# A change to a kernel

A Trainium2 kernel in raw Bass for eight cores. Each change is traced through the code before it is run; then its result is given, and at the end why.

## The inputs

From the reference program:

~~~python
D_MODEL = 1024
BATCH = 8
SEQ = 2048
DEPTH = 1
DEC_BATCH = 128
DEC_SEQ = 1
PAST_LEN = 16384
PAGE_SIZE = 128
POOL_WINDOWS = (2, 4, 8, 16)
N_POOL_GROUPS = len(POOL_WINDOWS)
POOL_WIDTH = D_MODEL // 2
POOL_GROUP = POOL_WIDTH // N_POOL_GROUPS
POOL_STATE = max(POOL_WINDOWS) - 1
GMLP_WIDTH = D_MODEL // 2
N_GMLP_GROUPS = 4
GMLP_GROUP = GMLP_WIDTH // N_GMLP_GROUPS
CHUNK = 128
D_FF = -(-8 * D_MODEL // (3 * 256)) * 256
IN_WIDTH = POOL_WIDTH + 2 * GMLP_WIDTH + 2 * D_MODEL
EPS = 1e-6
kernel_name = "pool_gmlp_gated_hybrid_step"
def setup_inputs(seed: int = 0) -> dict:
    key = jax.random.key(seed)
    ks = jax.random.split(key, 20)
    f32 = jnp.float32
    def nrm(k, shape, scale):
        return jax.random.normal(k, shape, f32) * scale
    def gain(k, shape):
        return 1.0 + 0.02 * jax.random.normal(k, shape, f32)
    return {
        "x_prompt": nrm(ks[0], (BATCH, SEQ, D_MODEL), 1.0),
        "x_sample": nrm(ks[1], (DEC_BATCH, DEC_SEQ, D_MODEL), 1.0),
        "state_pool": nrm(ks[2], (DEPTH, DEC_BATCH, POOL_STATE, POOL_WIDTH), 1.0),
        "w_in": nrm(ks[3], (DEPTH, D_MODEL, IN_WIDTH), D_MODEL ** -0.5),
        "g_mix": gain(ks[4], (DEPTH, D_MODEL)),
        "w_pool": nrm(ks[5], (DEPTH, N_POOL_GROUPS, POOL_GROUP, POOL_GROUP), POOL_GROUP ** -0.5),
        "s_pool": gain(ks[6], (DEPTH, POOL_WIDTH)),
        "w_s": nrm(ks[7], (DEPTH, N_GMLP_GROUPS, CHUNK, CHUNK), CHUNK ** -0.5),
        "b_s": gain(ks[8], (DEPTH, N_GMLP_GROUPS, CHUNK)),
        "g_v": gain(ks[9], (DEPTH, GMLP_WIDTH)),
        "w_pool_out": nrm(ks[10], (DEPTH, POOL_WIDTH, D_MODEL), POOL_WIDTH ** -0.5),
        "w_gmlp_out": nrm(ks[11], (DEPTH, GMLP_WIDTH, D_MODEL), GMLP_WIDTH ** -0.5),
        "w_out": nrm(ks[12], (DEPTH, D_MODEL, D_MODEL), D_MODEL ** -0.5),
        "g_ffn": gain(ks[13], (DEPTH, D_MODEL)),
        "w_gate": nrm(ks[14], (DEPTH, D_MODEL, D_FF), D_MODEL ** -0.5),
        "w_up": nrm(ks[15], (DEPTH, D_MODEL, D_FF), D_MODEL ** -0.5),
        "w_down": nrm(ks[16], (DEPTH, D_FF, D_MODEL), D_FF ** -0.5),
        "g_final": gain(ks[17], (D_MODEL,)),
    }
~~~

## The kernel

This version passes the check below. Parts that the changes do not touch are left out, as marked.

~~~python
import numpy as np
from contextlib import ExitStack
import concourse.bass as bass
import concourse.mybir as mybir
from concourse.bass_utils import run_bass_kernel_spmd
F32 = mybir.dt.float32
BF16 = mybir.dt.bfloat16
AF = mybir.ActivationFunctionType
ALU = mybir.AluOpType
D = 1024
DFF = 2816
NF = DFF // 128
SEQ = 2048
NSMP = 16
NCORES = 8
TPS = 1024
NSUP = SEQ // TPS
TW = TPS + NSMP
EPS = 1e-6
# ... lines 20 to 41 left out
class Prog:
    def __init__(self):
        self.streams = {e: [] for e in ENGS}
        self.seq = {e: 0 for e in ENGS}
        self.waited = {e: {} for e in ENGS}
# ... lines 47 to 77 left out
    def op(self, eng, fn, reads=(), writes=()):
        waits = self._deps(eng, reads, writes)
        self.seq[eng] += 1
        sk = 'E_' + eng
        tok = (sk, self.seq[eng], eng)
        self._commit(tok, reads, writes)
        self.streams[eng].append((waits, fn, sk, 1))
        return tok
    def dma(self, q, fn, sk, reads=(), writes=()):
        waits = self._deps(q, reads, writes)
        self.dcnt[sk] = self.dcnt.get(sk, 0) + 16
        tok = (sk, self.dcnt[sk], None)
        self._commit(tok, reads, writes)
        self.streams[q].append((waits, fn, sk, 16))
        return tok
    def wait_all(self, eng, sks):
        waits = [(sk, self.dcnt[sk]) for sk in sks if self.dcnt.get(sk, 0) > 0]
        self.streams[eng].append((waits, None, None, 0))
# ... lines 96 to 99 left out
    def run(self, eng, e, sems):
        for (waits, fn, sk, inc) in self.streams[eng]:
# ... lines 102 to 106 left out
            ins.then_inc(sems[sk], inc)
def build_nc():
# ... lines 109 to 117 left out
    rows = din("rows", [1, 2048])
# ... lines 119 to 132 left out
    nvs = dout("nvs", [NSMP, 512])
    st3 = st.rearrange("(b k) c -> b k c", k=15)
    es = ExitStack()
    with es:
# ... lines 137 to 141 left out
        hT = sb("hT", [128, 8, TW], BF16)
# ... lines 143 to 146 left out
        t1 = shr[:, 0:16 + TPS]
        t2 = shr[:, 16 + TPS:2 * (16 + TPS)]
# ... lines 149 to 158 left out
        gv_rep = sb("gv_rep", [128, 512], F32)
        ident_f = sb("ident_f", [128, 128], F32)
        ident_b = sb("ident_b", [128, 128], BF16)
# ... lines 162 to 174 left out
        mhalf = sb("mhalf", [128, 1], F32)
        NCOL = 96
        ss = sb("ss", [128, NCOL], F32)
        ms = sb("ms", [128, NCOL], F32)
        rs = sb("rs", [128, NCOL], F32)
# ... lines 180 to 184 left out
        junk = sb("junk", [128, 2, D], BF16)
        ftmp = sb("ftmp", [128, 2, 512], F32)
        gab = shr[:, 0:2048].rearrange("p (a b c) -> p a b c", a=2, b=2)
        vout = sb("vout", [16, 512], F32)
# ... lines 189 to 192 left out
        vtok = ovl[:, o:o + 9 * 512].rearrange("p (n c) -> p n c", n=9); o += 9 * 512
        sgT = ovl[:, o:o + 4 * TW].rearrange("p (g t) -> p g t", g=4); o += 4 * TW
        mergedT = ovl[:, o:o + 8 * TW].rearrange("p (g t) -> p g t", g=8); o += 8 * TW
        assert o <= 22880
        vg = ovl[:, 8 * TW + 9 * 512:8 * TW + 9 * 512 + 8 * 1024].bitcast(F32).rearrange("p (n c) -> p n c", n=8)
        actT = ovl[:, 0:NF * TW].rearrange("p (f t) -> p f t", f=NF)
        PS = [ps("ps%d" % i, [128, 512], F32) for i in range(NBANK)]
        PSB = [p[:, :].bitcast(BF16).rearrange("p (k t) -> p k t", k=8) for p in PS]
        P = Prog()
        state = {'bank': 0, 'col': 0, 'hb': 0, 'yo': 0, 'ft': 0, 'ga': 0, 'cp': 0, 'jk': 0, 'yb': 0}
        held = set()
        def bank():
            while True:
                b = state['bank']
                state['bank'] = (b + 1) % NBANK
                if b not in held:
                    return b
        def newcol():
            c = state['col']
            state['col'] += 1
            assert c < NCOL
            return c
        def nxt(key, n):
            v = state[key]
            state[key] = (v + 1) % n
            return v
# ... lines 219 to 231 left out
        def ring_issue(j, after=()):
# ... lines 233 to 235 left out
            dst = ring[:, slot, 0:ne].rearrange("p (c e) -> p c e", e=pc)
# ... lines 237 to 241 left out
        def ring_issue_halves(j, after=()):
            slot = j % NSLOT
            off, ne = blocks[j]
            for h_ in range(2):
                dst = ring[:, slot, h_ * (ne // 2):(h_ + 1) * (ne // 2)]
# ... lines 247 to 262 left out
        def cdma(q, dst, src, res, noncontig=False, own=None):
            def fn(e, dst=dst, src=src):
                if noncontig:
                    with nc.allow_non_contiguous_dma(reason="tiny constant"):
                        return e.dma_start(out=dst, in_=src)
                return e.dma_start(out=dst, in_=src)
# ... lines 269 to 274 left out
        def xload(sidx, slot, after=()):
# ... lines 276 to 284 left out
        for slot in range(2, 8):
# ... lines 286 to 311 left out
        def mm_group(out, lhs_fn, rhs_fn, n):
            def fn(e):
                ins = None
                for i in range(n):
                    ins = e.matmul(out=out, lhsT=lhs_fn(i), rhs=rhs_fn(i), start=(i == 0), stop=(i == n - 1))
                return ins
            return fn
        def mm_quads(b, lhs_fn, rhs_fn, n):
            def fn(e):
                ins = None
                for i in range(n):
                    j = i % 4
                    ins = e.matmul(out=PS[b][32 * j:32 * j + NSMP, :], lhsT=lhs_fn(i), rhs=rhs_fn(i),
                                   start=(i < 4), stop=(i >= n - 4), tile_position=(0, 32 * j))
                return ins
            return fn
        def add_quads(b, dst, dst_res, first):
            for j in range(4):
                src = PS[b][32 * j:32 * j + NSMP, :]
                if j == 0 and first:
                    P.op('dve', lambda e, src=src: e.tensor_copy(out=dst, in_=src), writes=[dst_res, ('ps', b)])
                else:
                    P.op('dve', lambda e, src=src: e.tensor_tensor(out=dst, in0=dst, in1=src, op=ALU.add),
                         reads=[dst_res], writes=[dst_res, ('ps', b)])
        def rstd_stages(src_ap, R, width, src_res, ms_eng='dve'):
            k = newcol()
            def st_sq():
                ji = nxt('jk', 2)
                P.op('act', lambda e: e.activation(out=junk[:R, ji, 0:width], in_=src_ap, func=AF.Square,
                                                   accum_out=ss[:R, k:k + 1]),
# ... lines 342 to 356 left out
        def norm_stages(slot, R, col0, grep, gres, by_dma=False, src=None, src_res=None, copy_eng='act'):
# ... lines 358 to 361 left out
            def st_h():
                hi = nxt('hb', 3)
# ... lines 364 to 368 left out
            def st_tr():
                hi = box['hi']
                dst = hT[:, :, col0:col0 + R]
# ... lines 372 to 376 left out
                def trf(e):
                    ins = None
                    for kc in range(8):
                        ins = e.transpose(out=PSB[b][:, kc, :R], in_=hb[:R, hi, kc * 128:(kc + 1) * 128],
                                          identity=ident_b[:R, :R])
# ... lines 382 to 408 left out
        def hT_res(tl):
            r = []
            for t in tl:
                r += [('hT', t, 0), ('hT', t, 1)]
            return r
        def ws_prep():
            wb_ = bank()
            def ws_tr(e):
                ins = None
                for g in range(4):
                    ins = e.transpose(out=PSB[wb_][:, g, :], in_=ws_nat[:, g, :], identity=ident_b[:, :])
# ... lines 420 to 447 left out
        for s in range(NSUP):
            tts = [(i, 128, i * 128) for i in range(8)]
# ... lines 450 to 456 left out
            cj, cslot, cres_ = ring_next()
            wv = slot_view(cslot, 0, 8, 512)
            def c_tile(slot, R, col0, wv=wv, cres_=cres_, after_mm=None, split=False):
                b = bank()
                P.op('pe', mm_group(PS[b][:R, :],
                                    lambda i, col0=col0, R=R: hT[:, i, col0:col0 + R],
                                    lambda i, wv=wv: wv[:, i, :], 8),
                     reads=cres_ + hT_res([slot]), writes=[('ps', b)])
                src, src_w = PS[b][:R, :], [('ps', b)]
                if after_mm is not None:
                    held.add(b)
                    after_mm()
                    held.discard(b)
                fi = nxt('ft', 2)
                k, v_sq, v_rs = rstd_stages(ftmp[:R, fi, :], R, 512, [('ftmp', fi)], ms_eng=('pool' if s == 0 else 'dve'))
                def v_gelu():
                    P.op('act', lambda e: e.activation(out=ftmp[:R, fi, :], in_=src, func=AF.Gelu_apprx_tanh),
                         reads=[], writes=[('ftmp', fi)] + src_w)
                    v_sq()
                def v_out():
                    if slot < 8:
                        P.op('dve', lambda e: e.scalar_tensor_tensor(
                            out=vtok[:R, slot, :], in0=ftmp[:R, fi, :], scalar=rs[:R, k:k + 1], in1=gv_rep[:R, :],
                            op0=ALU.mult, op1=ALU.mult),
                             reads=[('ftmp', fi), ('rs', k), 'gv'], writes=[('vtok', slot, g_) for g_ in range(4)])
                    else:
                        P.op('dve', lambda e: e.scalar_tensor_tensor(
                            out=vout[:R, :], in0=ftmp[:R, fi, :], scalar=rs[:R, k:k + 1], in1=gv_rep[:R, :],
                            op0=ALU.mult, op1=ALU.mult),
                             reads=[('ftmp', fi), ('rs', k), 'gv'], writes=['vout'])
                        P.op('dve', lambda e: e.tensor_copy(out=vtok[:R, slot, :], in_=vout[:R, :]),
                             reads=['vout'], writes=[('vtok', slot, g_) for g_ in range(4)])
                        P.dma('sp', lambda e: e.dma_start(out=nvs[:, :], in_=vout[:NSMP, :]), 'omisc', reads=['vout'])
                if split:
                    return v_gelu, v_rs, v_out
# ... lines 492 to 576 stand in the diff
                        warm(12)
# ... lines 578 to 595 stand in the diff
                        v_rs(lo_, lo_ + 3)
                        for t_ in range(lo_, lo_ + 3):
                            v_out(t_)
# ... lines 599 to 605 stand in the diff
            bj, bslot, bres = ring_next()
            wv = slot_view(bslot, 0, 8, 512)
            deferred_ops = []
            small_ops = []
            npp_pending = []
            mid_ops = []
            for g in range(4):
                w = 2 ** (g + 1)
                ai = g % 2
                abres = [('ab', ai, k_) for k_ in ('h', 0, 1, 2)]
                if s == 0:
                    P.op('pool', lambda e, ai=ai: e.memset(AB[:, ai, 0:16], 0.0), writes=[('ab', ai, 'h')])
                else:
                    P.op('pool', lambda e, ai=ai, g=g: e.tensor_copy(out=AB[:, ai, 0:16], in_=halo[:, g, :]),
                         reads=[('halo', g)], writes=[('ab', ai, 'h')])
                for ci, (c0, W, tl) in enumerate(nts):
                    b = bank()
                    P.op('pe', mm_group(PS[b][:, :W],
# ... lines 624 to 629 stand in the diff
                         reads=[], writes=[('ab', ai, ci), ('ps', b)])
                    if Wp < W:
# ... lines 632 to 639 stand in the diff
                    def OP(*a_, small=False, **k_):
                        if defer:
                            fn_ = lambda: P.op(*a_, **k_)
                            deferred_ops.append(fn_)
                            if small:
                                small_ops.append(fn_)
                        else:
                            P.op(*a_, **k_)
                    L = TPS
                    A = AB[:, ai, :]
                    OP('dve', lambda e, A=A: e.tensor_tensor(out=t1[:, 1:16 + L], in0=A[:, 1:16 + L],
                                                               in1=A[:, 0:15 + L], op=ALU.add),
                         reads=abres, writes=['t1'])
                    if g >= 1:
                        OP('dve', lambda e: e.tensor_tensor(out=t2[:, 3:16 + L], in0=t1[:, 3:16 + L],
                                                              in1=t1[:, 1:14 + L], op=ALU.add),
                             reads=['t1'], writes=['t2'])
                    if g >= 2:
                        OP('dve', lambda e: e.tensor_tensor(out=t1[:, 7:16 + L], in0=t2[:, 7:16 + L],
                                                              in1=t2[:, 3:12 + L], op=ALU.add),
                             reads=['t2'], writes=['t1'])
                    if g >= 3:
                        OP('dve', lambda e: e.tensor_tensor(out=t2[:, 15:16 + L], in0=t1[:, 15:16 + L],
                                                              in1=t1[:, 7:8 + L], op=ALU.add),
                             reads=['t1'], writes=['t2'])
                    wsum = t1 if g in (0, 2) else t2
                    wres = 't1' if g in (0, 2) else 't2'
                    OP('dve', lambda e, wsum=wsum, A=A, g=g, w=w: e.scalar_tensor_tensor(
                        out=pooled[:, g, 0:L], in0=wsum[:, 16:16 + L], scalar=1.0 / w, in1=A[:, 16:16 + L],
                        op0=ALU.mult, op1=ALU.subtract),
                         reads=[wres] + abres, writes=[('pooled', g)])
                    if s == 0:
                        OP('dve', lambda e, wsum=wsum, g=g: e.tensor_tensor(
                            out=tmp16[:, :], in0=wsum[:, 16:32], in1=invcnt[:, g, :], op=ALU.mult),
# ... lines 674 to 680 left out
                    else:
                        def npp_ops(A=A, g=g, abres=abres):
                            b = bank()
                            P.op('pe', lambda e: e.transpose(out=PS[b][:15, 0:128], in_=A[:, L + 1:L + 16],
                                                             identity=ident_f[:, :]),
# ... lines 686 to 694 left out
                    if s == 0:
                        def smp_ops(g=g, w=w):
                            b = bank()
                            P.op('pe', mm_group(PS[b][:, 0:NSMP],
# ... lines 699 to 701 left out
                            P.op('dve', lambda e: e.scalar_tensor_tensor(
                                out=pooled[:, g, TPS:TW], in0=aTs[:, g, :], scalar=(1.0 / w - 1.0),
                                in1=PS[b][:, 0:NSMP], op0=ALU.mult, op1=ALU.add),
                                 reads=[('aTs', g)], writes=[('pooled', g, 's'), ('ps', b)])
                        mid_ops.append(smp_ops)
                if g == 3:
                    for _ in range(3):
                        deferred_ops.pop(0)()
                pool_chain(defer=(g >= 2))
            while npp_pending:
                npp_pending.pop(0)()
            ring_release(bj)
            if s == 0:
                def atr_ops():
                    b = bank()
                    def atr(e):
                        ins = None
                        for g in range(4):
                            ins = e.transpose(out=PS[b][:NSMP, g * 128:(g + 1) * 128], in_=aTs[:, g, :],
                                              identity=ident_f[:, :])
                        return ins
                    P.op('pe', atr, reads=[('aTs', g) for g in range(4)] + ['ident_f'], writes=[('ps', b)])
                    P.op('act', lambda e: e.activation(out=npsbuf[:NSMP, :], in_=PS[b][:NSMP, :], func=AF.Copy),
                         reads=[], writes=[('ybuf', 2), ('ps', b)])
                    P.dma('sp', lambda e: e.dma_start(out=nps[:, 14, :], in_=npsbuf[:NSMP, :]), 'omisc',
                          reads=[('ybuf', 2)])
                mid_ops.append(atr_ops)
            dj, dslot, dres = ring_next()
            wv = slot_view(dslot, 0, 8, 512)
# ... lines 731 to 742 stand in the diff
                            scalar1=w00rep[:NSMP, g:g + 1], scalar2=b0rep[:NSMP, g:g + 1],
                            op0=ALU.mult, op1=ALU.add),
                             reads=[('vtok', 8, g), 'w00'], writes=[('ftmp', 1)])
                    P.op('dve', lambda e: e.tensor_tensor(out=vtok[:NSMP, 8, :], in0=ftmp[:NSMP, 0, :],
                                                          in1=ftmp[:NSMP, 1, :], op=ALU.mult),
                         reads=[('ftmp', 0), ('ftmp', 1)], writes=[('vtok', 8, g) for g in range(4)])
                    return
                P.op('pe', mm_group(PS[b][:, :], lambda i: hT[:, i, col0:col0 + 128], lambda i: wv[:, i, :], 8),
                     reads=dres + hT_res([slot]), writes=[('ps', b)])
                P.op('act', lambda e: e.activation(out=vg[:, slot, :], in_=PS[b][:, :], func=AF.Gelu_apprx_tanh),
                     writes=[('vg', slot), ('ps', b)])
            def sg_turn(slot, R, col0):
                P.dma('sp', lambda e: e.dma_start_transpose(out=sgT[:, :, col0:col0 + R], in_=vtok[:R, slot, :]),
                      'sg%d' % slot, reads=[('vtok', slot, g) for g in range(4)], writes=[('sgT', slot)])
            def spat(lo, hi, g):
                n_t = hi - lo
                b = bank()
                P.op('pe', lambda e: e.matmul(
                    out=PS[b][:, 0:n_t * 128].rearrange("p (j c) -> p j c", j=n_t), lhsT=wsT[:, g, :],
                    rhs=vtok[:, lo:hi, g * 128:(g + 1) * 128], start=True, stop=True),
                     reads=[('vtok', t, g) for t in range(lo, hi)] + [('wsT', g)], writes=[('ps', b)])
                P.op('dve', lambda e: e.scalar_tensor_tensor(
                    out=vtok[:, lo:hi, g * 128:(g + 1) * 128],
                    in0=PS[b][:, 0:n_t * 128].rearrange("p (j c) -> p j c", j=n_t),
                    scalar=bsc[:, g:g + 1], in1=vg[:, lo:hi, g * 128:(g + 1) * 128],
                    op0=ALU.add, op1=ALU.mult),
                     reads=[('vg', t) for t in range(lo, hi)] + ['bsc'],
# ... lines 770 to 780 stand in the diff
                                                                  in_=ybuf[:, 2, g_ * 128:(g_ + 1) * 128],
                                                                  func=AF.Copy, scale=spT[:, g_:g_ + 1]),
# ... lines 783 to 789 stand in the diff
                    deferred_ops.pop(0)()
                    while deferred_ops and deferred_ops[0] in small_ops:
                        deferred_ops.pop(0)()
            while sp_q:
# ... lines 794 to 804 stand in the diff
                mid_ops.pop(0)()
            ring_release(dj)
            if s == NSUP - 1:
                P.dma('sp', lambda e: e.dma_start(out=npp[:, :], in_=nppbuf[:15, :]), 'omisc',
                      reads=[('nppbuf', g) for g in range(4)])
            for q in range(4):
                ej, eslot, eres = ring_next()
                fj, fslot, fres = ring_next()
                gaw = slot_view(eslot, 0, 8, 256)
                gbw = slot_view(eslot, 2048, 8, 256)
                pow_ = slot_view(fslot, 0, 4, 256)
                gow = slot_view(fslot, 1024 if s == 0 else 0, 4, 256)
                for dl in range(2):
                    d = 2 * q + dl
# ... lines 819 to 832 stand in the diff
                                def mpo_mm(e, bM=bM, h_=h_, pow_=pow_):
                                    ins = None
                                    for j_ in range(2):
                                        ins = e.matmul(out=PS[bM][:, j_ * 256:(j_ + 1) * 256],
                                                       lhsT=wpool_b[:, 2 * h_ + j_, :], rhs=pow_[:, 2 * h_ + j_, :],
                                                       start=True, stop=True)
                                    return ins
                                P.op('pe', mpo_mm, reads=fres + [('wpool', 2 * h_), ('wpool', 2 * h_ + 1)],
                                     writes=[('ps', bM)])
                                P.op('act', lambda e, bM=bM, h_=h_, q=q: e.activation(
# ... lines 843 to 848 stand in the diff
                             reads=eres + hT_res(tl), writes=[('ps', bB)])
                        P.op('act', lambda e, bB=bB, gi=gi, W=W: e.activation(
                            out=gab[:, gi, 1, :W], in_=PS[bB][:, :W], func=AF.Sigmoid),
                             reads=[], writes=[('gab', gi, 1), ('ps', bB)])
                        def q_part(bQ=bQ, gi=gi, c0=c0, W=W, dl=dl, gow=gow, tl=tl, fres=fres):
                            P.op('pe', mm_group(PS[bQ][:, :W],
                                                lambda i, dl=dl, gow=gow: gow[:, i, dl * 128:(dl + 1) * 128],
                                                lambda i, c0=c0, W=W: sgT[:, i, c0:c0 + W], 4),
                                 reads=fres + [('sgT', t_) for t_ in tl], writes=[('ps', bQ)])
                            P.op('dve', lambda e, bQ=bQ, gi=gi, W=W: e.tensor_tensor(
                                out=gab[:, gi, 1, :W], in0=gab[:, gi, 1, :W], in1=PS[bQ][:, :W], op=ALU.mult),
                                 reads=[('gab', gi, 1)], writes=[('gab', gi, 1), ('ps', bQ)])
                        def p_part(bP=bP, gi=gi, c0=c0, W=W, d=d, q=q):
                            P.op('pe', mm_group(PS[bP][:, :W],
                                                lambda i, d=d: mpo[:, i, d * 128:(d + 1) * 128],
                                                lambda i, c0=c0, W=W: pooled[:, i, c0:c0 + W], 4),
                                 reads=[('mpo', q, h_) for h_ in range(2)] + [('pooled', gg) for gg in range(4)]
                                 + ([('pooled', gg, 's') for gg in range(4)] if c0 + W > TPS else []), writes=[('ps', bP)])
                            P.op('dve', lambda e, bP=bP, gi=gi, W=W: e.tensor_tensor(
                                out=gab[:, gi, 0, :W], in0=gab[:, gi, 0, :W], in1=PS[bP][:, :W], op=ALU.mult),
                                 reads=[('gab', gi, 0)], writes=[('gab', gi, 0), ('ps', bP)])
                        if s == 0 and dl == 0 and c0 == 0:
                            q_part()
# ... lines 872 to 877 stand in the diff
                             reads=[('gab', gi, 0), ('gab', gi, 1)],
                             writes=[('mergedT', d, c0)] + [('vg', t_) for t_ in range(9)])
                        if s > 0 and carry['late']:
                            carry['late'].pop(0)()
                ring_release(ej)
                ring_release(fj)
                if s == 0 and q == 0:
                    late_sp_consts()
            def h_mm(gw, uw, hres, fl, c0, W, tl):
                bG = bank(); bU = bank()
                P.op('pe', mm_group(PS[bG][:, :W],
                                    lambda i: gw[:, i, fl * 128:(fl + 1) * 128],
                                    lambda i: hT[:, i, c0:c0 + W], 8),
                     reads=hres + hT_res(tl), writes=[('ps', bG)])
                P.op('pe', mm_group(PS[bU][:, :W],
                                    lambda i: uw[:, i, fl * 128:(fl + 1) * 128],
                                    lambda i: hT[:, i, c0:c0 + W], 8),
                     reads=hres + hT_res(tl), writes=[('ps', bU)])
                return bG, bU
            def h_evac(f, c0, W, bG, bU):
                fi = nxt('ft', 2)
                P.op('act', lambda e: e.activation(out=ftmp[:, fi, :W], in_=PS[bG][:, :W], func=AF.Silu),
                     reads=[], writes=[('ftmp', fi), ('ps', bG)])
                P.op('dve', lambda e: e.tensor_tensor(
                    out=actT[:, f, c0:c0 + W], in0=ftmp[:, fi, :W], in1=PS[bU][:, :W], op=ALU.mult),
                     reads=[('ftmp', fi)], writes=[('actT', f, c0), ('ps', bU)])
# ... lines 904 to 908 left out
            for _ in range(2):
                hj0, hslot0, hres0 = ring_next()
                hblk.append((hj0, slot_view(hslot0, 0, 8, 256), slot_view(hslot0, 2048, 8, 256), hres0))
# ... lines 912 to 937 left out
            n_ = len(steps)
# ... lines 939 to 943 left out
            def h_do(jj, fl, ni):
                hj_, gw, uw, hres = hblk[jj]
                c0, W, tl = nts[ni]
# ... lines 947 to 968 left out
            for bk, (f0, nf) in enumerate(fgroups[:2]):
                for half in range(2):
                    ij, islot, ires = ring_next()
                    wv = slot_view(islot, 0, 8, 512)
# ... lines 973 to 1018 left out
            for (slot, R, col0) in (tts[4:8] + tts[:4] + tts[8:]):
# ... lines 1020 to 1034 left out
                def sq_half(half, slot=slot, R=R, ks=ks):
                    ji = nxt('jk', 2)
                    k_ = ks[half]
# ... lines 1038 to 1041 left out
                def st_rs(R=R, ks=ks):
                    ka, kb = ks
# ... lines 1044 to 1064 left out
                def y_store(yb, lo, hi, q='sp', slot=slot, t0=t0):
                    yi, ysl, yres = yb
                    dst = yp[t0 + slot * 128:t0 + (slot + 1) * 128, lo:hi] if slot < 8 else ys[:, lo:hi]
# ... lines 1068 to 1077 left out
            if prefetch:
                nsd = {t_: norm_stages(t_, 128, t_ * 128, gmix_rep, 'gmix', by_dma=(t_ < 7)) for t_ in (4, 5, 6, 7)}
# ... lines 1080 to 1109 left out
            else:
                n_ = len(steps)
# ... lines 1112 to 1136 left out
        P.wait_all('sp', ['o0', 'o1', 'o2', 'o3', 'o4', 'oz', 'omisc'])
        sems = {}
        for key in P.sem_keys():
            sems[key] = es.enter_context(nc.semaphore(key))
        with nc.Block() as block:
            @block.sync
            def _(e):
                P.run('sp', e, sems)
            @block.gpsimd
            def _(e):
                P.run('pool', e, sems)
            @block.scalar
            def _(e):
                P.run('act', e, sems)
            @block.vector
            def _(e):
                P.run('dve', e, sems)
            @block.tensor
            def _(e):
# ... lines 1156 to 1189 left out
    rows = np.zeros((1, 2048), dtype=np.float32)
# ... lines 1191 to 1215 left out
~~~

## The check

Each version is built for the chip and then run in the instruction-level simulator with its race detector on. The run must end, and the outputs must be finite and agree with the reference within bounds. A version can fail by a data race, a semaphore race, a deadlock, NaN or inf, wrong values, a read of memory that it has not written, or a refusal by the build. The simulator fills memory that was never written with NaN and refuses most reads of bytes that still belong to an earlier tile. The race detector takes semaphore waits and drains, with what follows from them, as order. Queue order serves between TensorE's matmuls and transposes, except in the row-tile case below; on another engine it does not order a compute instruction's write after an earlier compute instruction's read, whatever the distance. It also counts as data races, when nothing orders them, two engines on one PSUM bank and 32-partition quadrant, reads included; two matmuls from different row tiles of one tiling mode into one bank and quadrant; and two Pool instructions in which different Q7 cores both read or both write the same 16 partitions, the cores being counted from each operand's start partition. A wait on an engine's compute instruction covers its earlier compute instructions. Most reads of SBUF or PSUM bytes last written under another tensor's name are refused, padding included.

## Change 1, to the kernel above

~~~diff
--- before.py
+++ after.py
@@ -492,85 +492,94 @@
                 v_gelu()
                 v_rs()
                 v_out()
+            hts = tts[:2] + tts[8:] + tts[2:8]
             if s == 0:
-                hts = tts[:2] + tts[8:] + tts[2:8]
                 hst = [norm_stages(slot, R, col0, gmix_rep, 'gmix', copy_eng='dve') for (slot, R, col0) in hts]
-                n_ = len(hts)
-                kv = [newcol() for _ in range(n_)]
-                def at(t_, fn_):
-                    if 0 <= t_ < n_:
-                        fn_(t_)
-                def v_dst(t_):
-                    slot, R, col0 = hts[t_]
-                    return vg[:, slot, :] if slot < 8 else ftmp[:R, 0, :]
-                vbank = {}
-                def v_part(t_, h_, wv=wv):
-                    slot, R, col0 = hts[t_]
-                    if h_ == 0:
-                        vbank[t_] = bank()
-                        held.add(vbank[t_])
-                    b = vbank[t_]
-                    def fn(e, wv=wv):
-                        ins = None
-                        for i in range(4 * h_, 4 * h_ + 4):
-                            ins = e.matmul(out=PS[b][:R, :], lhsT=hT[:, i, col0:col0 + R], rhs=wv[:, i, :],
-                                           start=(i == 0), stop=(i == 7))
-                        return ins
-                    P.op('pe', fn, reads=[cres_[h_]] + hT_res([slot]), writes=[('ps', b)])
-                def v_mm(t_):
-                    if t_ == 0:
-                        v_part(0, 0)
-                    elif t_ == 1:
-                        v_part(1, 0)
-                        v_part(0, 1)
-                    elif t_ == 2:
-                        v_part(1, 1)
-                        v_part(2, 0)
-                        v_part(2, 1)
-                    else:
-                        v_part(t_, 0)
-                        v_part(t_, 1)
-                def v_gelu(t_):
-                    slot, R, col0 = hts[t_]
-                    b = vbank[t_]
-                    vd = v_dst(t_)
-                    P.op('act', lambda e: e.activation(out=vd, in_=PS[b][:R, :], func=AF.Gelu_apprx_tanh),
-                         writes=[('vg', slot), ('ps', b)] + ([('ftmp', 0)] if slot == 8 else []))
-                    held.discard(b)
-                def v_sq(t_):
-                    slot, R, col0 = hts[t_]
-                    vd = v_dst(t_)
-                    k = kv[t_]
-                    ji = nxt('jk', 2)
-                    P.op('act', lambda e: e.activation(out=junk[:R, ji, 0:512], in_=vd, func=AF.Square,
-                                                       accum_out=ss[:R, k:k + 1]),
-                         reads=[('vg', slot)], writes=[('ss', k), ('junk', ji)])
-                def v_rs(lo, hi):
-                    ka, kb = kv[lo], kv[hi - 1] + 1
-                    P.op('pool', lambda e: e.tensor_scalar(out=ms[:, ka:kb], in0=ss[:, ka:kb], scalar1=1.0 / 512,
-                                                           scalar2=EPS, op0=ALU.mult, op1=ALU.add),
-                         reads=[('ss', k_) for k_ in range(ka, kb)], writes=[('ms', k_) for k_ in range(ka, kb)])
-                    P.op('pool', lambda e: e.tensor_tensor(out=rs[:, ka:kb], in0=ms[:, ka:kb],
-                                                           in1=mhalf[:, 0:1].to_broadcast([128, kb - ka]), op=ALU.pow),
-                         reads=[('ms', k_) for k_ in range(ka, kb)] + ['mhalf'],
-                         writes=[('rs', k_) for k_ in range(ka, kb)])
-                def v_out(t_):
-                    slot, R, col0 = hts[t_]
-                    vd = v_dst(t_)
-                    k = kv[t_]
-                    dst, dres = (vtok[:, slot, :], [('vtok', slot, g_) for g_ in range(4)]) if slot < 8 else (vout[:, :], ['vout'])
-                    P.op('dve', lambda e: e.scalar_tensor_tensor(
-                        out=dst, in0=vd, scalar=rs[:R, k:k + 1], in1=gv_rep[:R, :], op0=ALU.mult, op1=ALU.mult),
-                         reads=[('vg', slot), ('rs', k), 'gv'], writes=dres + ([('ftmp', 0)] if slot == 8 else []))
-                    if slot == 8:
-                        P.op('dve', lambda e: e.tensor_copy(out=vtok[:R, 8, :], in_=vout[:, :]),
-                             reads=['vout'], writes=[('vtok', 8, g_) for g_ in range(4)])
-                        P.dma('sp', lambda e: e.dma_start(out=nvs[:, :], in_=vout[:, :]), 'omisc', reads=['vout'])
+            n_ = len(hts)
+            kv = [newcol() for _ in range(n_)]
+            def at(t_, fn_):
+                if 0 <= t_ < n_:
+                    fn_(t_)
+            def v_dst(t_):
+                slot, R, col0 = hts[t_]
+                return vg[:, slot, :] if slot < 8 else ftmp[:R, 0, :]
+            vbank = {}
+            def v_part(t_, h_, wv=wv):
+                slot, R, col0 = hts[t_]
+                if h_ == 0:
+                    vbank[t_] = bank()
+                    held.add(vbank[t_])
+                b = vbank[t_]
+                def fn(e, wv=wv):
+                    ins = None
+                    for i in range(4 * h_, 4 * h_ + 4):
+                        ins = e.matmul(out=PS[b][:R, :], lhsT=hT[:, i, col0:col0 + R], rhs=wv[:, i, :],
+                                       start=(i == 0), stop=(i == 7))
+                    return ins
+                P.op('pe', fn, reads=[cres_[h_]] + hT_res([slot]), writes=[('ps', b)])
+            def v_mm(t_):
+                if s > 0:
+                    v_part(t_, 0)
+                    v_part(t_, 1)
+                elif t_ == 0:
+                    v_part(0, 0)
+                elif t_ == 1:
+                    v_part(1, 0)
+                    v_part(0, 1)
+                elif t_ == 2:
+                    v_part(1, 1)
+                    v_part(2, 0)
+                    v_part(2, 1)
+                else:
+                    v_part(t_, 0)
+                    v_part(t_, 1)
+            def v_gelu(t_):
+                slot, R, col0 = hts[t_]
+                b = vbank[t_]
+                vd = v_dst(t_)
+                P.op('act', lambda e: e.activation(out=vd, in_=PS[b][:R, :], func=AF.Gelu_apprx_tanh),
+                     writes=[('vg', slot), ('ps', b)] + ([('ftmp', 0)] if slot == 8 else []))
+                held.discard(b)
+            def v_sq(t_):
+                slot, R, col0 = hts[t_]
+                vd = v_dst(t_)
+                k = kv[t_]
+                ji = nxt('jk', 2)
+                P.op('act', lambda e: e.activation(out=junk[:R, ji, 0:512], in_=vd, func=AF.Square,
+                                                   accum_out=ss[:R, k:k + 1]),
+                     reads=[('vg', slot)], writes=[('ss', k), ('junk', ji)])
+            def v_rs(lo, hi):
+                ka, kb = kv[lo], kv[hi - 1] + 1
+                P.op('pool', lambda e: e.tensor_scalar(out=ms[:, ka:kb], in0=ss[:, ka:kb], scalar1=1.0 / 512,
+                                                       scalar2=EPS, op0=ALU.mult, op1=ALU.add),
+                     reads=[('ss', k_) for k_ in range(ka, kb)], writes=[('ms', k_) for k_ in range(ka, kb)])
+                P.op('pool', lambda e: e.tensor_tensor(out=rs[:, ka:kb], in0=ms[:, ka:kb],
+                                                       in1=mhalf[:, 0:1].to_broadcast([128, kb - ka]), op=ALU.pow),
+                     reads=[('ms', k_) for k_ in range(ka, kb)] + ['mhalf'],
+                     writes=[('rs', k_) for k_ in range(ka, kb)])
+            def v_out(t_):
+                slot, R, col0 = hts[t_]
+                vd = v_dst(t_)
+                k = kv[t_]
+                dst, dres = (vtok[:, slot, :], [('vtok', slot, g_) for g_ in range(4)]) if slot < 8 else (vout[:, :], ['vout'])
+                P.op('dve', lambda e: e.scalar_tensor_tensor(
+                    out=dst, in0=vd, scalar=rs[:R, k:k + 1], in1=gv_rep[:R, :], op0=ALU.mult, op1=ALU.mult),
+                     reads=[('vg', slot), ('rs', k), 'gv'], writes=dres + ([('ftmp', 0)] if slot == 8 else []))
+                if slot == 8:
+                    P.op('dve', lambda e: e.tensor_copy(out=vtok[:R, 8, :], in_=vout[:, :]),
+                         reads=['vout'], writes=[('vtok', 8, g_) for g_ in range(4)])
+                    P.dma('sp', lambda e: e.dma_start(out=nvs[:, :], in_=vout[:, :]), 'omisc', reads=['vout'])
+            if s == 0:
                 vsq_at = {9: (0, 1), 10: (2, 3), 11: (4, 5), 12: (6,), 13: (7,), 14: (8,)}
                 vrs_at = {11: 0, 12: 3, 14: 6}
                 warm(10)
                 for i_ in range(n_ + 6):
-                    at(i_ - 4, v_mm)
+                    if i_ == 4:
+                        hst[2][4]()
+                        for (t_, h_) in ((0, 0), (1, 0), (2, 0), (0, 1), (1, 1), (2, 1)):
+                            v_part(t_, h_)
+                    elif i_ > 6:
+                        at(i_ - 4, v_mm)
                     at(i_ - 1, lambda t_: hst[t_][2]())
                     at(i_ - 1, lambda t_: hst[t_][3]())
                     if i_ == 1:
@@ -578,18 +587,19 @@
                     if i_ == 3:
                         while row_later:
                             row_later.pop(0)()
-                    at(i_ - 2, lambda t_: hst[t_][4]())
+                    if i_ != 4:
+                        at(i_ - 2, lambda t_: hst[t_][4]())
                     at(i_, lambda t_: hst[t_][0]())
                     at(i_, lambda t_: hst[t_][1]())
                     at(i_ - 5, v_gelu)
                     for t_ in vsq_at.get(i_, ()):
                         v_sq(t_)
-                    if i_ == 7:
+                    if i_ == 5:
                         ring_issue(1)
                     if i_ == 8:
                         late_pool_consts()
                         mid_sp_consts()
-                    if i_ == 9:
+                    if i_ == 7:
                         ring_issue(2)
                     if i_ in vrs_at:
                         lo_ = vrs_at[i_]
@@ -599,7 +609,15 @@
             else:
                 nsd = carry['nsd45']
                 for c_ in range(8):
-                    c_tile(*tts[c_], after_mm=(nsd[7][3] if c_ == 2 else None))
+                    v_mm(c_)
+                    if c_ == 2:
+                        nsd[7][3]()
+                    v_gelu(c_)
+                    v_sq(c_)
+                    if c_ in (3, 7):
+                        v_rs(c_ - 3, c_ + 1)
+                        for t_ in range(c_ - 3, c_ + 1):
+                            v_out(t_)
             if s == 0:
                 ring_issue(3)
             ring_release(cj)
@@ -624,6 +642,8 @@
                                         lambda i, g=g, wv=wv: wv[:, i, g * 128:(g + 1) * 128],
                                         lambda i, c0=c0, W=W: hT[:, i, c0:c0 + W], 8),
                          reads=bres + hT_res(tl), writes=[('ps', b)])
+                    if len(npp_pending) > 1 or (npp_pending and g >= 2):
+                        npp_pending.pop(0)()
                     Wp = min(W, TPS - c0)
                     P.op('act', lambda e, b=b, ai=ai, c0=c0, W=Wp: e.activation(
                         out=AB[:, ai, 16 + c0:16 + c0 + W], in_=PS[b][:, :W], func=AF.Copy),
@@ -632,8 +652,6 @@
                         P.op('act', lambda e, b=b, g=g, Wp=Wp, W=W: e.activation(
                             out=aTs[:, g, :], in_=PS[b][:, Wp:W], func=AF.Copy),
                              reads=[], writes=[('aTs', g), ('ps', b)])
-                while npp_pending:
-                    npp_pending.pop(0)()
                 if s == 0 and g == 3:
                     ws_prep()
                 def pool_chain(g=g, w=w, ai=ai, abres=abres, defer=False):
@@ -731,12 +749,11 @@
             def u_tile(slot, R, col0, wv=wv, dres=dres):
                 b = bank()
                 if slot == 8:
-                    P.op('pe', mm_quads(b, lambda i: hT[:, i, TPS:TW], lambda i: wv[:, i, :], 8),
+                    P.op('pe', mm_group(PS[b][:NSMP, :], lambda i: hT[:, i, TPS:TW], lambda i: wv[:, i, :], 8),
                          reads=dres + hT_res([8]), writes=[('ps', b)])
-                    add_quads(b, ftmp[:NSMP, 0, :], ('ftmp', 0), True)
-                    P.op('act', lambda e: e.activation(out=ftmp[:NSMP, 0, :], in_=ftmp[:NSMP, 0, :],
+                    P.op('act', lambda e: e.activation(out=ftmp[:NSMP, 0, :], in_=PS[b][:NSMP, :],
                                                        func=AF.Gelu_apprx_tanh),
-                         reads=[('ftmp', 0)], writes=[('ftmp', 0)])
+                         writes=[('ftmp', 0), ('ps', b)])
                     for g in range(4):
                         P.op('pool', lambda e, g=g: e.tensor_scalar(
                             out=ftmp[:NSMP, 1, g * 128:(g + 1) * 128], in0=vtok[:NSMP, 8, g * 128:(g + 1) * 128],
@@ -770,11 +787,19 @@
                      writes=[('vtok', t, g) for t in range(lo, hi)] + [('ps', b)])
                 if g == 3:
                     for t in range(lo, hi):
-                        sg_turn(t, 128, t * 128)
+                        if t < 6:
+                            sg_turn(t, 128, t * 128)
+                        else:
+                            pe_turns.append(t)
             sp_at = {3: (0, 4), 5: (4, 6), 7: (6, 8)} if s == 0 else {3: (0, 4), 7: (4, 8)}
             sp_q = []
+            pe_turns = []
             for (slot, R, col0) in tts[:8]:
                 u_tile(slot, R, col0)
+                if slot == 3:
+                    for (slot_, R_, col_) in tts[8:]:
+                        u_tile(slot_, R_, col_)
+                        sg_turn(slot_, R_, col_)
                 if s == 0 and slot == 4:
                     for g_ in range(4):
                         P.op('act', lambda e, g_=g_: e.activation(out=wpool_b[:, g_, :],
@@ -783,7 +808,7 @@
                              reads=[('ybuf', 2), 'spT'], writes=[('wpool', g_)])
                 if slot in sp_at:
                     sp_q += [sp_at[slot] + (g,) for g in range(4)]
-                for _ in range(1 if slot < 5 else 2):
+                for _ in range(2):
                     if sp_q:
                         spat(*sp_q.pop(0))
                 if deferred_ops:
@@ -794,11 +819,20 @@
                 spat(*sp_q.pop(0))
             while mid_ops:
                 mid_ops.pop(0)()
-            for (slot, R, col0) in tts[8:]:
-                u_tile(slot, R, col0)
-                sg_turn(slot, R, col0)
             P.op('act', lambda e: e.activation(out=stmp[:, 0:1], in_=mhalf[:, 0:1], func=AF.Sigmoid),
                  reads=['mhalf'], writes=['stmp'])
+            def sg_turn_pe(t):
+                b = bank()
+                def tr(e):
+                    ins = None
+                    for g in range(4):
+                        ins = e.transpose(out=PSB[b][:, g, :], in_=vtok[:, t, g * 128:(g + 1) * 128],
+                                          identity=ident_b[:, :])
+                    return ins
+                P.op('pe', tr, reads=[('vtok', t, g) for g in range(4)] + ['ident_b'], writes=[('ps', b)])
+                P.op('act', lambda e: e.activation(out=sgT[:, :, t * 128:(t + 1) * 128], in_=PSB[b][:, 0:4, :],
+                                                   func=AF.Copy),
+                     writes=[('sgT', t), ('ps', b)])
             while deferred_ops:
                 deferred_ops.pop(0)()
             while mid_ops:
@@ -819,14 +853,6 @@
                     for (c0, W, tl) in nts:
                         gi = nxt('ga', 2)
                         bA = bank(); bB = bank(); bP = bank(); bQ = bank()
-                        P.op('pe', mm_group(PS[bA][:, :W],
-                                            lambda i, dl=dl, gaw=gaw: gaw[:, i, dl * 128:(dl + 1) * 128],
-                                            lambda i, c0=c0, W=W: hT[:, i, c0:c0 + W], 8),
-                             reads=eres + hT_res(tl), writes=[('ps', bA)])
-                        over = [] if (q or dl) else (['t1'] if gi == 0 else ['t1', 't2'])
-                        P.op('act', lambda e, bA=bA, gi=gi, W=W: e.activation(
-                            out=gab[:, gi, 0, :W], in_=PS[bA][:, :W], func=AF.Sigmoid),
-                             reads=[], writes=[('gab', gi, 0), ('ps', bA)] + over)
                         if s == 0 and dl == 0 and c0 == 0:
                             for h_ in range(2):
                                 bM = bank()
@@ -843,6 +869,14 @@
                                     out=mpo[:, 2 * h_:2 * h_ + 2, q * 256:(q + 1) * 256],
                                     in_=PS[bM][:, :].rearrange("p (j c) -> p j c", j=2), func=AF.Copy),
                                      writes=[('mpo', q, h_), ('ps', bM)])
+                        P.op('pe', mm_group(PS[bA][:, :W],
+                                            lambda i, dl=dl, gaw=gaw: gaw[:, i, dl * 128:(dl + 1) * 128],
+                                            lambda i, c0=c0, W=W: hT[:, i, c0:c0 + W], 8),
+                             reads=eres + hT_res(tl), writes=[('ps', bA)])
+                        over = [] if (q or dl) else (['t1'] if gi == 0 else ['t1', 't2'])
+                        P.op('act', lambda e, bA=bA, gi=gi, W=W: e.activation(
+                            out=gab[:, gi, 0, :W], in_=PS[bA][:, :W], func=AF.Sigmoid),
+                             reads=[], writes=[('gab', gi, 0), ('ps', bA)] + over)
                         P.op('pe', mm_group(PS[bB][:, :W],
                                             lambda i, dl=dl, gbw=gbw: gbw[:, i, dl * 128:(dl + 1) * 128],
                                             lambda i, c0=c0, W=W: hT[:, i, c0:c0 + W], 8),
@@ -872,6 +906,8 @@
                             p_part()
                         else:
                             p_part()
+                            while pe_turns and c0 > 0:
+                                sg_turn_pe(pe_turns.pop(0))
                             q_part()
                         P.op('dve', lambda e, gi=gi, d=d, c0=c0, W=W: e.tensor_tensor(
                             out=mergedT[:, d, c0:c0 + W], in0=gab[:, gi, 0, :W], in1=gab[:, gi, 1, :W], op=ALU.add),
~~~

### Trace

1. Hunks in order.
 - c phase: the `v_*` helpers leave the `s == 0` branch, and `v_mm` gains an `s > 0` case. For s=0, round `i_ == 4` issues `hst[2][4]()` and six half-matmuls. `ring_issue(1)` and `ring_issue(2)` come two rounds earlier. For s=1, `c_tile` is replaced by `v_mm`/`v_gelu`/`v_sq` with `v_rs`/`v_out` in fours, on `vg`, `vtok`, `ss`, `ms`, `rs`.
 - `npp_pending` is popped inside the `ci` loop.
 - `u_tile(8)` uses `mm_group` instead of quads, and moves to slot 3 with its `sg_turn`.
 - `spat` is paced two per slot; tiles 6 and 7 go to `pe_turns`.
 - `sg_turn_pe`: one bank, four transposes, an ACT copy into `sgT`.
 - The `mpo` matmuls move ahead of the bA group; `pe_turns` drain between `p_part` and `q_part`.

2. Rounds for s=0. Originally `at(i_ - 4, v_mm)` gave t=0,1,2 at i_=4,5,6. Now all six halves come at i_=4, and `elif i_ > 6` resumes with t=3 at 7. Nothing is skipped or doubled. Is `hT` ready for t=2 (slot 8)? Its stage 3 ran at i_=3 (`at(i_ - 1, ...)`), and `hst[2][4]()` stands directly before the matmuls. `if i_ != 4` drops only the second call for t=2. Tiles 0 and 1 had stage 4 at i_=2 and 3.

3. Banks there: `held.add(vbank[t_])` holds three from i_=4. `v_gelu` frees t=0 at 5, t=1 at 6 and t=2 at 7; t=3 is taken at 7, just before the third is freed. The maximum is about four, and a transpose takes another. The three interleaved groups sit in different banks, each with `start=(i == 0)`, so no group clears another's written-bits, which the Trainium skill's PSUM page describes as cleared per bank and quadrant.

4. `ring_issue(1)` at 5 and `(2)` at 7: could they overwrite something live? They load blocks 1 and 2 into `slot = j % NSLOT`, first use if NSLOT exceeds 2. The body and queue are left out; nothing printed ties them to `late_pool_consts`.

5. s=1, c phase. `hts` equals `tts[:2] + tts[8:] + tts[2:8]`, which with no sample tile is slots 0 to 7 in order. `kv` takes eight columns in one comprehension, so they are contiguous. `c_tile` also took one column per tile, so NCOL pressure is equal. Trip c_=3: `v_rs(0, 4)` reads `ss` for tiles 0-3, all written by `v_sq` with R=128. Trip 7 does `v_rs(4, 8)`. `mhalf` is already used so in s=0.

6. `reads=[cres_[h_]]` now indexes two resources for a block that may have been loaded in one DMA. The content of `cres_` from `ring_next` is left out; a one-entry list would raise an index error. The name is a list, as `cres_ + hT_res(...)` shows, and was indexed by 0 and 1 for s=0. This remains a small doubt.

7. Does writing `vg` earlier in s=1 race with `actT` of s=0? `vg` starts at 8*1040+4608 = 12928, which is `mergedT`'s place, and spans 8192 elements to 21120. `actT` covers rows f=12..20 there, read by down-projection matmuls on PE. `v_gelu` writes `('ps', b)`, so it waits for the c matmul on PE, and a wait on that instruction covers PE's earlier ones, the down matmuls among them. `mergedT` writes also carry `('vg', t_)`. The unseen part is whether `carry['late']` holds PE readers of `actT`; `vtok`, also under `actT`, was already written in this phase by the passing kernel's `v_out`, ordered by the same PE chain.

8. Within s=1: `v_sq` and `v_out` list `('vg', slot)` as reads, and `u_tile` writes `('vg', slot)`, so its ACT write waits for the DVE read. `v_gelu` of tile 2 comes after `nsd[7][3]()`, which takes a different bank because bank 2's is held. The deferred lambdas capture `vd`, `b`, `k`, `ka`, `kb` as locals of each call, so late binding does not mix tiles.

9. `npp_pending` in s=1. After g=0: one entry; g=1 has length 1 and g<2, so no pop; after g=1: two. At g=2, ci=0 the matmul is followed by npp(0), before the ACT write to `AB[0]`. Was `AB[0]` already altered? The pool copy wrote columns 0:16 only; npp reads `A[:, L+1:L+16]`, columns 1025..1039. The later ACT writes of `('ab', 0, ci)` wait on the reader of `abres`. ci=1 pops npp(1), before g=3 touches `AB[1]`. With `defer=(g >= 2)`, npp(2) and npp(3) do not go to `npp_pending`; they come later, out of `deferred_ops`. `npp_ops` has its own local `b`, and ACT binds `b=b` afterwards to the outer one. This is sound.

10. `u_tile(8)`: `mm_group(PS[b][:NSMP, :])` writes 16 partitions of 512 columns, one bank. ACT reads exactly these into `ftmp[:NSMP, 0, :]` and marks `('ps', b)` and `('ftmp', 0)`. Removing `add_quads` removes only DVE operations tied to that bank. Inputs at slot 3: `vtok` 8 from `v_out`, all in the c phase; `w00` tracked. Where `w00` is loaded is left out, yet the functions emitted between slot 3 and the old place (`spat`, `smp_ops`, `atr_ops`, the wpool scaling) do not print a write of it. `late_sp_consts()` comes later than both places.

11. `spat` pacing. s=0: slot 3 g0,g1; slot 4 g2,g3; slots 5,6 finish (4,6); slot 7 begins (6,8) and the drain ends it. s=1: slots 3,4, then 7 and the drain. Every `vg` tile is emitted first, and both give `pe_turns = [6, 7]`.

12. `sg_turn_pe`: `PSB[b]` is [128, 8, 128] bf16, and four transposes fill planes 0..3, aligned unit-step runs of 128 as a 2-byte transpose needs. out[p, g, r] = vtok[r, g*128+p], the layout of the DMA transpose. The ACT copy reads [128, 4, 128] into an equal view and writes `('sgT', t)`. ACT waits on PE, so it is after any older `actT` reader.

13. Are tiles 6 and 7 present before `q_part` reads them? `while pe_turns and c0 > 0` runs in the second chunk, before its `q_part`. The chunk at c0=0 needs W at most 512, so tiles 0..3 at most, all by DMA. The s=0 special branch has c0=0 only. Had the chunk at 0 reached tile 6, the read would precede the write; 512 columns forbid it.

14. Banks in the gate loop: bA, bB, bP, bQ then two for the turns or two bM, six in all; any reuse would still be tracked through `('ps', b)`. `mpo` earlier needs `fres` and `wpool`, the latter emitted at slot 4; both loads precede in `ring_next`. bA's sigmoid with `over` still precedes bB's, so the `t1`/`t2` guard holds. No wait cycle appears, since the f load does not depend on these PE operations.

15. No fault is found in printed lines. The riskiest new access is the early `vg` write in s=1 over `actT`, closed by `writes=[('vg', slot), ('ps', b)]` and its wait on PE. Residual doubt lies in `cres_[1]`, the unseen ring and `late` code. The forecast is a pass.

Verdict before the run: it passes the check (chance of passing: 83 in 100).

### Result

The version passed the check.

## Why change 1 passed

A near version failed with a data race:

~~~text
RaceCondition: Serialization hazard (transpose DMA then transpose DMA): the earlier instruction completes at semaphore $133 >= 16 and engine Activation has only waited for $133 >= 0 when the current instruction issues; two descriptor streams (different issuing engines or SWDGE queues) may have crossbar transposes in flight at the same time. On trn2 both complete with status ok while whole source rows can land in the wrong columns of both destinations. Make that engine wait for the value the earlier instruction completes at, its full completion count: a smaller count, or waiting only until the earlier instruction has issued, is not enough.
Earlier instruction:
[cut]
~~~

From that version to this one:

~~~diff
--- before.py
+++ after.py
@@ -769,6 +769,6 @@
                 P.op('act', lambda e: e.activation(out=vg[:, slot, :], in_=PS[b][:, :], func=AF.Gelu_apprx_tanh),
                      writes=[('vg', slot), ('ps', b)])
-            def sg_turn(slot, R, col0, q='sp'):
-                P.dma(q, lambda e: e.dma_start_transpose(out=sgT[:, :, col0:col0 + R], in_=vtok[:R, slot, :]),
+            def sg_turn(slot, R, col0):
+                P.dma('sp', lambda e: e.dma_start_transpose(out=sgT[:, :, col0:col0 + R], in_=vtok[:R, slot, :]),
                       'sg%d' % slot, reads=[('vtok', slot, g) for g in range(4)], writes=[('sgT', slot)])
             def spat(lo, hi, g):
@@ -788,11 +788,11 @@
                 if g == 3:
                     for t in range(lo, hi):
-                        if t in (0, 2, 4, 5):
+                        if t < 6:
                             sg_turn(t, 128, t * 128)
                         else:
-                            act_turns.append(t)
+                            pe_turns.append(t)
             sp_at = {3: (0, 4), 5: (4, 6), 7: (6, 8)} if s == 0 else {3: (0, 4), 7: (4, 8)}
             sp_q = []
-            act_turns = []
+            pe_turns = []
             for (slot, R, col0) in tts[:8]:
                 u_tile(slot, R, col0)
@@ -822,7 +822,16 @@
             P.op('act', lambda e: e.activation(out=stmp[:, 0:1], in_=mhalf[:, 0:1], func=AF.Sigmoid),
                  reads=['mhalf'], writes=['stmp'])
-            for t in (1, 3):
-                act_turns.remove(t)
-                sg_turn(t, 128, t * 128, 'act')
+            def sg_turn_pe(t):
+                b = bank()
+                def tr(e):
+                    ins = None
+                    for g in range(4):
+                        ins = e.transpose(out=PSB[b][:, g, :], in_=vtok[:, t, g * 128:(g + 1) * 128],
+                                          identity=ident_b[:, :])
+                    return ins
+                P.op('pe', tr, reads=[('vtok', t, g) for g in range(4)] + ['ident_b'], writes=[('ps', b)])
+                P.op('act', lambda e: e.activation(out=sgT[:, :, t * 128:(t + 1) * 128], in_=PSB[b][:, 0:4, :],
+                                                   func=AF.Copy),
+                     writes=[('sgT', t), ('ps', b)])
             while deferred_ops:
                 deferred_ops.pop(0)()
@@ -876,7 +885,4 @@
                             out=gab[:, gi, 1, :W], in_=PS[bB][:, :W], func=AF.Sigmoid),
                              reads=[], writes=[('gab', gi, 1), ('ps', bB)])
-                        while act_turns:
-                            t_ = act_turns.pop(0)
-                            sg_turn(t_, 128, t_ * 128, 'act')
                         def q_part(bQ=bQ, gi=gi, c0=c0, W=W, dl=dl, gow=gow, tl=tl, fres=fres):
                             P.op('pe', mm_group(PS[bQ][:, :W],
@@ -901,4 +907,6 @@
                         else:
                             p_part()
+                            while pe_turns and c0 > 0:
+                                sg_turn_pe(pe_turns.pop(0))
                             q_part()
                         P.op('dve', lambda e, gi=gi, d=d, c0=c0, W=W: e.tensor_tensor(
~~~

The easiest place to break is the transpose of gated tiles into `sgT`. The kernel uses two routes: `sg_turn`, a crossbar transpose by DMA, and `sg_turn_pe`, a TensorE transpose with an ACT copy.

The near version split the first route: tiles 0, 2, 4 and 5 (and 8 in s=0) on `'sp'`, tiles 1, 3, 6 and 7 on `'act'`. Each transpose names only its own `('vtok', slot, g)` and `('sgT', slot)`. In what is printed, no shared resource makes ACT wait for SP. The message says so: Activation "has only waited for $133 >= 0" where 16 is needed. The pair is cut; likely an SP `sg_turn` followed by an ACT one.

The rule comes from the message and a skill page: transposes on two descriptor streams must be separated by the earlier one's full completion count, because together they corrupt both destinations silently. On a chip this is real harm; not run there.

Here `P.dma('sp', ...)` puts tiles 0 to 5 and 8 on one stream, and `pe_turns` sends 6 and 7 to TensorE, which uses no crossbar. `while pe_turns and c0 > 0` fills them before the second chunk's `q_part`.

The trace in hindsight. Steps 11 to 13 decide it: they place each tile's transpose and its reader correctly. They never ask whether two issuing engines transpose at once, the risk that the near version ran into; step 15 names the early `vg` write as riskiest instead.

Step 3 is false in "The maximum is about four", said of the `vbank` banks: three of them are held at i_=4, and at i_=7 they are those of tiles 2 and 3 only, so their maximum is three, the transposes' banks apart.

Steps 4, 6, 10 and 14 rest partly on left-out lines: the ring, the length of `cres_`, the load of `w00`, and the order of the ring loads. The pass settles these doubts for the simulator, `cres_[1]` and the `carry['late']` readers of step 7 included.

To carry over. When transposes are moved between routes or queues, list the issuing engine of every crossbar transpose and look for a wait on the full completion count between different streams, because tracking by source and destination tiles alone supplies none.
